# Work moved between engines in the S5 mixer (state scan rotation, input scaling, kernel-matrix load) and reordered matmul pairs in the windowed attention

A Trainium2 kernel in raw Bass, reviewed for correctness before it was run.

## The reference

~~~python
import math
import jax, jax.numpy as jnp
from jax import lax
import numpy as np
D_MODEL = 1024
BATCH = 1
SEQ = 512
DEPTH = 2
D_FF = 2816
EPS = 1e-6
A_HEADS = 8
A_KV_HEADS = 2
A_HEAD_DIM = 64
WINDOW = 128
B_HEADS = 4
B_KEY_DIM = 128
B_VAL_DIM = 128
B_CHUNK = 32
S5_GROUP = 16
S5_GROUPS = D_MODEL // S5_GROUP
S5_STATE = 64
S5_DT_MIN = 1e-3
S5_DT_MAX = 1e-1
A_Q_W = A_HEADS * A_HEAD_DIM
A_KV_W = A_KV_HEADS * A_HEAD_DIM
B_W = B_HEADS * B_KEY_DIM
MIX_SPLITS = (A_Q_W, A_Q_W + A_KV_W, A_Q_W + 2 * A_KV_W, A_Q_W + 2 * A_KV_W + B_W, A_Q_W + 2 * A_KV_W + 2 * B_W, A_Q_W + 2 * A_KV_W + 3 * B_W)
MIX_IN = A_Q_W + 2 * A_KV_W + 4 * B_W
MIX_OUT = A_Q_W + B_HEADS * B_VAL_DIM
N_EVEN = (DEPTH + 1) // 2
N_ODD = DEPTH // 2
kernel_name = 'hybrid_swa_hgrn2_s5_macaron'
def _rmsnorm(x, g):
    x32 = x.astype(jnp.float32)
    y = x32 * lax.rsqrt(jnp.mean(x32 * x32, axis=-1, keepdims=True) + EPS)
    return (y * g.astype(jnp.float32)).astype(x.dtype)
def _swiglu(h, w_in, w_out):
    gate, up = jnp.split(h @ w_in, 2, axis=-1)
    return (jax.nn.silu(gate) * up) @ w_out
def _alibi_slopes():
    s = 2.0 ** (-8.0 * np.arange(1, A_HEADS + 1) / A_HEADS)
    return jnp.asarray(s, dtype=jnp.float32).reshape(A_KV_HEADS, A_HEADS // A_KV_HEADS)
def _sliding_window_gqa(q, k, v, sinks):
    b, l, _ = q.shape
    nb = l // WINDOW
    grp = A_HEADS // A_KV_HEADS
    qb = q.reshape(b, nb, WINDOW, A_KV_HEADS, grp, A_HEAD_DIM)
    kb = k.reshape(b, nb, WINDOW, A_KV_HEADS, A_HEAD_DIM)
    vb = v.reshape(b, nb, WINDOW, A_KV_HEADS, A_HEAD_DIM)
    pad = ((0, 0), (1, 0), (0, 0), (0, 0), (0, 0))
    kw = jnp.concatenate([jnp.pad(kb[:, :-1], pad), kb], axis=2)
    vw = jnp.concatenate([jnp.pad(vb[:, :-1], pad), vb], axis=2)
    s = jnp.einsum('bnqhgd,bnkhd->bnhgqk', qb, kw, preferred_element_type=jnp.float32) * (A_HEAD_DIM ** -0.5)
    qpos = jnp.arange(WINDOW) + WINDOW
    kpos = jnp.arange(2 * WINDOW)
    dist_i = qpos[:, None] - kpos[None, :]
    in_band = (dist_i >= 0) & (dist_i < WINDOW)
    has_prev = (jnp.arange(nb)[:, None, None] > 0) | (kpos[None, None, :] >= WINDOW)
    mask = in_band[None] & has_prev
    dist = dist_i.astype(jnp.float32)
    s = s - _alibi_slopes()[:, :, None, None] * dist
    s = jnp.where(mask[None, :, None, None], s, -jnp.inf)
    sink = sinks.astype(jnp.float32).reshape(A_KV_HEADS, grp)[None, None, :, :, None, None]
    m = jnp.maximum(jnp.max(s, axis=-1, keepdims=True), sink)
    p = jnp.exp(s - m)
    denom = jnp.sum(p, axis=-1, keepdims=True) + jnp.exp(sink - m)
    o = jnp.einsum('bnhgqk,bnkhd->bnhgqd', p / denom, vw.astype(jnp.float32))
    o = o.transpose(0, 1, 4, 2, 3, 5).reshape(b, l, A_Q_W)
    return o.astype(q.dtype)
def _hgrn2(q, f_logit, i_val, g, lb):
    b, l, _ = q.shape
    nc = l // B_CHUNK
    def heads(t):
        return t.astype(jnp.float32).reshape(b, nc, B_CHUNK, B_HEADS, -1).transpose(0, 3, 1, 2, 4)
    lbh = lb.astype(jnp.float32).reshape(B_HEADS, 1, 1, B_KEY_DIM)
    f = lbh + (1.0 - lbh) * jax.nn.sigmoid(heads(f_logit))
    k = 1.0 - f
    qh = jax.nn.silu(heads(q))
    vh = heads(i_val)
    cum = jnp.cumsum(jnp.log(f), axis=3)
    q_dec = qh * jnp.exp(cum)
    k_inv = k * jnp.exp(-cum)
    k_end = k * jnp.exp(cum[:, :, :, -1:] - cum)
    causal = jnp.tril(jnp.ones((B_CHUNK, B_CHUNK), dtype=bool))
    scores = jnp.where(causal, jnp.einsum('bhnqd,bhnkd->bhnqk', q_dec, k_inv), 0.0)
    o = jnp.einsum('bhnqk,bhnkv->bhnqv', scores, vh)
    chunk_decay = jnp.exp(cum[:, :, :, -1])
    chunk_kv = jnp.einsum('bhnkd,bhnkv->bhndv', k_end, vh)
    def step(state, inp):
        dec, kv = inp
        return dec[..., None] * state + kv, state
    s0 = jnp.zeros((b, B_HEADS, B_KEY_DIM, B_VAL_DIM), jnp.float32)
    _, s_start = lax.scan(step, s0, (jnp.moveaxis(chunk_decay, 2, 0), jnp.moveaxis(chunk_kv, 2, 0)))
    o = o + jnp.einsum('bhnqd,nbhdv->bhnqv', q_dec, s_start)
    o = o.transpose(0, 2, 3, 1, 4).reshape(b, l, B_HEADS, B_VAL_DIM)
    o = o * lax.rsqrt(jnp.mean(o * o, axis=-1, keepdims=True) + EPS)
    gate = jax.nn.silu(g.astype(jnp.float32)).reshape(b, l, B_HEADS, B_VAL_DIM)
    return (o * gate).reshape(b, l, B_HEADS * B_VAL_DIM).astype(q.dtype)
def _complex_linear_combine(e1, e2):
    ar1, ai1, br1, bi1 = e1
    ar2, ai2, br2, bi2 = e2
    ar = ar2 * ar1 - ai2 * ai1
    ai = ar2 * ai1 + ai2 * ar1
    br = ar2 * br1 - ai2 * bi1 + br2
    bi = ar2 * bi1 + ai2 * br1 + bi2
    return (ar, ai, br, bi)
def _s5(u, a_re, a_im, log_step, b_re, b_im, c_re, c_im, d_skip):
    b, l, _ = u.shape
    u32 = u.astype(jnp.float32)
    lam_r = a_re.astype(jnp.float32)
    lam_i = a_im.astype(jnp.float32)
    step = jnp.exp(log_step.astype(jnp.float32))[:, None]
    mag = jnp.exp(step * lam_r)
    ab_r = mag * jnp.cos(step * lam_i)
    ab_i = mag * jnp.sin(step * lam_i)
    den = lam_r * lam_r + lam_i * lam_i
    coef_r = ((ab_r - 1.0) * lam_r + ab_i * lam_i) / den
    coef_i = (ab_i * lam_r - (ab_r - 1.0) * lam_i) / den
    br = b_re.astype(jnp.float32)
    bi = b_im.astype(jnp.float32)
    bb_r = coef_r[..., None] * br - coef_i[..., None] * bi
    bb_i = coef_r[..., None] * bi + coef_i[..., None] * br
    ug = u32.reshape(b, l, S5_GROUPS, S5_GROUP)
    bu_r = jnp.einsum('blgc,gpc->blgp', ug, bb_r)
    bu_i = jnp.einsum('blgc,gpc->blgp', ug, bb_i)
    a_shape = (1, l, S5_GROUPS, S5_STATE)
    ar = jnp.broadcast_to(ab_r[None, None], a_shape)
    ai = jnp.broadcast_to(ab_i[None, None], a_shape)
    _, _, xr, xi = lax.associative_scan(_complex_linear_combine, (ar, ai, bu_r, bu_i), axis=1)
    y = jnp.einsum('blgp,gcp->blgc', xr, c_re.astype(jnp.float32)) - jnp.einsum('blgp,gcp->blgc', xi, c_im.astype(jnp.float32))
    return y.reshape(b, l, D_MODEL) + d_skip.astype(jnp.float32) * u32
def setup_inputs(seed: int = 0) -> dict:
    key = jax.random.key(seed)
    ks = jax.random.split(key, 18)
    f32 = jnp.float32
    def nrm(k, shape, scale):
        return jax.random.normal(k, shape, f32) * scale
    n = jnp.arange(S5_STATE, dtype=f32)
    return {
        'x': nrm(ks[0], (BATCH, SEQ, D_MODEL), 1.0),
        'norm_g': 1.0 + nrm(ks[1], (DEPTH, 3, D_MODEL), 0.02),
        'ffn_w_in': nrm(ks[2], (DEPTH, 2, D_MODEL, 2 * D_FF), D_MODEL ** -0.5),
        'ffn_w_out': nrm(ks[3], (DEPTH, 2, D_FF, D_MODEL), D_FF ** -0.5),
        'mix_w_in': nrm(ks[4], (N_EVEN, D_MODEL, MIX_IN), D_MODEL ** -0.5),
        'attn_sinks': nrm(ks[5], (N_EVEN, A_HEADS), 0.5),
        'hgrn_lb': nrm(ks[6], (N_EVEN, B_HEADS * B_KEY_DIM), 0.1),
        'mix_w_out': nrm(ks[7], (N_EVEN, MIX_OUT, D_MODEL), MIX_OUT ** -0.5),
        's5_a_re': -0.5 + nrm(ks[8], (N_ODD, S5_GROUPS, S5_STATE), 0.01),
        's5_a_im': math.pi * n + nrm(ks[9], (N_ODD, S5_GROUPS, S5_STATE), 0.01),
        's5_log_step': jax.random.uniform(ks[10], (N_ODD, S5_GROUPS), f32, math.log(S5_DT_MIN), math.log(S5_DT_MAX)),
        's5_b_re': nrm(ks[11], (N_ODD, S5_GROUPS, S5_STATE, S5_GROUP), (2 * S5_GROUP) ** -0.5),
        's5_b_im': nrm(ks[12], (N_ODD, S5_GROUPS, S5_STATE, S5_GROUP), (2 * S5_GROUP) ** -0.5),
        's5_c_re': nrm(ks[13], (N_ODD, S5_GROUPS, S5_GROUP, S5_STATE), S5_STATE ** -0.5),
        's5_c_im': nrm(ks[14], (N_ODD, S5_GROUPS, S5_GROUP, S5_STATE), S5_STATE ** -0.5),
        's5_d': nrm(ks[15], (N_ODD, D_MODEL), 1.0),
        's5_w_glu': nrm(ks[16], (N_ODD, D_MODEL, 2 * D_MODEL), D_MODEL ** -0.5),
        'final_g': 1.0 + nrm(ks[17], (D_MODEL,), 0.02),
    }
def reference(x, norm_g, ffn_w_in, ffn_w_out, mix_w_in, attn_sinks, hgrn_lb, mix_w_out, s5_a_re, s5_a_im, s5_log_step, s5_b_re, s5_b_im, s5_c_re, s5_c_im, s5_d, s5_w_glu, final_g):
    lb_p = jax.nn.softmax(hgrn_lb.astype(jnp.float32), axis=0)
    lb_all = jnp.cumsum(lb_p, axis=0) - lb_p[0]
    for layer in range(DEPTH):
        x = x + 0.5 * _swiglu(_rmsnorm(x, norm_g[layer, 0]), ffn_w_in[layer, 0], ffn_w_out[layer, 0])
        h = _rmsnorm(x, norm_g[layer, 1])
        if layer % 2 == 0:
            e = layer // 2
            q_a, k_a, v_a, q_b, f_b, i_b, g_b = jnp.split(h @ mix_w_in[e], MIX_SPLITS, axis=-1)
            attn = _sliding_window_gqa(q_a, k_a, v_a, attn_sinks[e])
            rec = _hgrn2(q_b, f_b, i_b, g_b, lb_all[e])
            mix = jnp.concatenate([attn, rec], axis=-1) @ mix_w_out[e]
        else:
            o = layer // 2
            y = _s5(h, s5_a_re[o], s5_a_im[o], s5_log_step[o], s5_b_re[o], s5_b_im[o], s5_c_re[o], s5_c_im[o], s5_d[o])
            y = jax.nn.gelu(y).astype(x.dtype)
            val, gate = jnp.split(y @ s5_w_glu[o], 2, axis=-1)
            mix = val * jax.nn.sigmoid(gate)
        x = x + mix.astype(x.dtype)
        x = x + 0.5 * _swiglu(_rmsnorm(x, norm_g[layer, 2]), ffn_w_in[layer, 1], ffn_w_out[layer, 1])
    return _rmsnorm(x, final_g)
_drawn_inputs = setup_inputs
def setup_inputs(seed=0):
    import zlib
    import numpy as np
    out = dict(_drawn_inputs(seed))
    spreads = {}
    factors = {'attn_sinks': 7.79,
     's5_a_re': 8.0,
     's5_b_re': 3.256,
     's5_b_im': 3.243,
     's5_c_re': 3.238,
     's5_c_im': 3.3,
     'final_g': 2.87}
    for name, (base, spread) in spreads.items():
        noise = np.random.default_rng([zlib.crc32(name.encode()), seed]).standard_normal(out[name].shape)
        drawn = base * np.exp(spread * noise) if base else spread * noise
        out[name] = __import__('jax').numpy.asarray(drawn.astype(out[name].dtype))
    for name, factor in factors.items():
        out[name] = (out[name] * factor).astype(out[name].dtype)
    return out
~~~

## The kernel before

This version passed the check below.

Parts that the change does not touch are left out, as marked.

~~~python
from contextlib import ExitStack
import numpy as np
import concourse.bass as bass
from concourse import mybir
F32 = mybir.dt.float32
F32R = mybir.dt.float32r
I32 = mybir.dt.int32
ACT = mybir.ActivationFunctionType
ALU = mybir.AluOpType
AX = mybir.AxisListType
P = 128
EPS = 1e-6
RING = 4
LEAD = 2
CH = 32
MASKED = 1e30
POOL_CONSTS = 9
POOL_COUNT = 2
POOL_ALL = POOL_CONSTS + 2
S5_SMALL = (1, 0)
S5_KERNELS = (2, 0)
S5_SINES = (2, 1)
MK_STORES = 19
TWO_PI = 6.283185307179586
TWO_PI_PARTS = (6.28125, 0.001934051513671875, 1.2556659146e-06)
ROUND = 12582912.0
ROUND_10 = 12288.0
PI_BELOW = 3.1415925
def trunk(nc, x_t, norm_g, ffn_w_in, ffn_w_out, mix_w_in, attn_sinks, hgrn_lb, mix_w_out, s5_a_re, s5_a_im,
          s5_log_step, s5_b_re, s5_b_im, s5_bt_re, s5_bt_im, s5_c_re, s5_c_im, s5_d, s5_w_glu, final_g, out_t):
    D, T = x_t.shape
    F = ffn_w_out.shape[2]
    KD = D // P
    NT = T // P
    HALVES = 2
    KF = F // P // HALVES
    SLAB_IN, SLAB_OUT = KD * P, KF * P
    SLAB = max(SLAB_IN, SLAB_OUT)
    HEADS = attn_sinks.shape[1]
    AD = 64
    AT = HEADS * AD // P
    BH = hgrn_lb.shape[1]
    KV_W = 2 * AD
    COL_K, COL_V = HEADS * AD, HEADS * AD + KV_W
    COL_BQ = HEADS * AD + 2 * KV_W
    COL_BF, COL_BI, COL_BG = COL_BQ + BH * P, COL_BQ + 2 * BH * P, COL_BQ + 3 * BH * P
    NCH = T // CH
    CPT = P // CH
    NORMS = [0, 2, 3, 5]
    NORM_MIX, NORM_S5, NORM_FIN = 1, 4, 6
    SPLIT_NORMS = [0, 1, 2, 3, 5]
    PAIRS = s5_a_re.shape[1]
    NS = P // 2
    GC = s5_bt_re.shape[0]
    G = 2 * PAIRS
    L = P // GC
    NC = T // L
    PPB = 512 // NC
    PER = PAIRS // KD
    KIB = 1024
# ... lines 61 to 69 left out
    with ExitStack() as ctx:
# ... lines 71 to 76 left out
        def sem(name):
            return ctx.enter_context(nc.semaphore(name))
# ... lines 79 to 150 left out
        QUARTERS = 4
        GQ = G // QUARTERS
        PQ = PAIRS // QUARTERS
# ... lines 154 to 186 left out
        turn_t, o = at("turn_t", [P, PAIRS, NC], o)
        c_count, o = at("c_count", [P, NC], o)
        theta_hi, o = at("theta_hi", [P, PAIRS], o)
        theta_lo, o = at("theta_lo", [P, PAIRS], o)
        s5_bm, _ = at("s5_bm", [P, G, 2, NS], o_tmp)
        s5_c, _ = at("s5_c", [P, PAIRS, 2, L * GC], o_tmp)
        s5_t, o = at("s5_t", [P, G, P], o_h)
        rot = []
        for name in "abc":
            r, o = at("rot_" + name, [P, 2, PPB * NC], o)
            rot.append(r)
        assert o <= o_ring
        y_hi, o = at("y_hi", [P, KD, T], o_h, F32R)
        y_lo, o = at("y_lo", [P, KD, T], o, F32R)
        sig, o = at("sig", [P, 2, T], o)
        glu, o = at("glu", [P, 2, T], o)
        assert o <= o_ring
        s5_xg, _ = at("s5_xg", [P, KD, T], o_xg)
        s5_y, _ = at("s5_y", [P, KD, L, PER * GC], o_xg)
        s5_u, _ = at("s5_u", [P, G, NC], o_xg + KD * T * 4)
        sines, o = at("sines", [P, 2, PAIRS, NC], o_ring)
        decays, o = at("decays", [P, 2, PPB, NC], o)
        assert o <= o_ring + RING * SLAB * 4
        s5_x, o = at("s5_x", [P, 2, PAIRS, NC], o_ring + 2 * RING * SLAB * 4)
        assert o <= o_norm
        def dram(name, *shape):
            return nc.dram_tensor(name, shape, F32).ap()
# ... lines 214 to 220 left out
        bank = [ctx.enter_context(nc.psum_tensor(f"bank{i}", [P, 512], F32)) for i in range(8)]
# ... lines 222 to 314 left out
        decays_ready = sem("decays_ready")
        k_summed = sem("k_summed")
        k_ready = sem("k_ready")
        k_diag = sem("k_diag")
        k_stored = sem("k_stored")
        bm_loaded = [sem(f"bm_loaded{i}") for i in range(2)]
        t_loaded = sem("t_loaded")
        u_tile = sem("u_tile")
        u_stored = sem("u_stored")
        u_loaded = [sem(f"u_loaded{q}") for q in range(PAIRS // PPB)]
        row_ready = sem("row_ready")
        row_taken = sem("row_taken")
        u_ready = sem("u_ready")
        st_ready = sem("st_ready")
        st_taken = sem("st_taken")
        scanned = sem("scanned")
        x_scanned = sem("x_scanned")
        y_ready = sem("y_ready")
        y_taken_a = sem("y_taken_a")
        y_taken_d = sem("y_taken_d")
        yt_ready = sem("yt_ready")
        gelu_ready = sem("gelu_ready")
        y_hi_ready = sem("y_hi_ready")
        y_lo_ready = sem("y_lo_ready")
        glu_sig = sem("glu_sig")
# ... lines 340 to 349 left out
        MIX_COLS = [COL_BF + i * P for i in range(BH)] + [COL_BQ + i * P for i in range(BH)] \
# ... lines 351 to 355 left out
        swiglu(2)
        phase("mixer1", count=2 * KD, size=SLAB_IN)
        swiglu(3)
        total = len(sizes)
        w_in = [ffn_w_in[f // 2, f % 2].rearrange("(k p) c -> p k c", p=P) for f in range(4)]
        w_out = [ffn_w_out[f // 2, f % 2].rearrange("(k p) c -> p k c", p=P) for f in range(4)]
        w_glu = s5_w_glu.rearrange("(k p) c -> p k c", p=P)
        w_mix = mix_w_in.rearrange("(k p) c -> p k c", p=P)
        w_mix_out = mix_w_out.rearrange("(k p) c -> p k c", p=P)
        late = [s0 + i for kind, _, _, s0 in phases if kind == "mixer1" for i in range(LEAD)]
        def group(pair, g):
            return 2 * PER * (pair // PER) + PER * g + pair % PER
        def y_bank(k):
            return bank[k // 2 + QUARTERS * (k % 2)]
        def slot(s):
            return s % RING
        def arrived(s, per=1):
            return 16 * (s // RING + 1)
        def split(s):
            return RING + s + 1
        def used(s):
            return RING + s + 1
        def xg_count(n, k):
            return SPLIT_NORMS.index(n) * KD + k + 1
        STEPS = 4 * BH
        UNITS = [(n, tp, g) for n in range(NT) for tp in range(AT // 2) for g in range(2)]
        SLOPES = [2.0 ** (-8.0 * (h + 1) / HEADS) for h in range(HEADS)]
        def taken(v):
            return sum(2 if n else 1 for n, _, _ in UNITS[:v + 1])
        block = ctx.enter_context(nc.Block())
        @block.sync
        def _(sp):
# ... lines 388 to 391 left out
            for kind, f, half, s0 in phases:
# ... lines 393 to 422 left out
                elif kind == "mixer0_out":
                    for d in range(KD):
# ... lines 425 to 427 left out
                        for g in range(2):
                            sp.dma_start(dst[g * AD:(g + 1) * AD, 0:AT, :],
                                         mix_w_out[g * AT * AD:(g + 1) * AT * AD, d * P:(d + 1) * P]
                                         .rearrange("(t r) c -> r t c", r=AD)).then_inc(slab_loaded[slot(s)], 16)
                        sp.dma_start(dst[:, AT:KD, :], w_mix_out[:, AT:KD, d * P:(d + 1) * P])\
                          .then_inc(slab_loaded[slot(s)], 16)
                elif kind == "mixer1":
# ... lines 435 to 439 left out
                    for k in range(KD):
                        sp.wait_ge(u_tile, k + 1)
                        sp.dma_start(dram_u[k * P:(k + 1) * P, :], s5_xg[:, k, :]).then_inc(u_stored, 16)
                        if k % 2 == 1:
                            q = k // 2
                            sp.wait_ge(u_stored, 16 * (k + 1))
                            for j in range(L):
                                sp.dma_start(s5_u[j * GC:(j + 1) * GC, q * gq:(q + 1) * gq, :],
                                             du[j][:, q * gq:(q + 1) * gq, :]).then_inc(u_loaded[q], 16)
                    for q in range(QUARTERS):
                        sp.wait_ge(st_ready, q + 1)
                        for part in range(2):
                            sp.dma_start(s5_c[:, q * PQ:(q + 1) * PQ, part, :],
                                         dram_c[:, part, q * PQ:(q + 1) * PQ, GC:]).then_inc(c_loaded[q], 16)
                    sp.wait_ge(scanned, 2 * QUARTERS)
                    for n in range(2 * KD):
                        glu_slab(n)
# ... lines 457 to 471 left out
        def _(act):
            steps = [0]
            def split_hi(s, n, i=0):
                act.wait_ge(slab_loaded[slot(s)], in_ring(s) + i * 16)
                act.wait_ge(slab_used, s + 1 + i * RING)
                act.activation(w_hi[:, slot(s), 0:n], raw[:, slot(s), 0:n], ACT.Copy).then_inc(slab_hi, 1)
            def split_ahead(s, count):
# ... lines 479 to 500 left out
            def norm_root(n):
                if n == NORM_S5:
                    act.wait_ge(row_ready, 1)
                    act.activation(r_row[:], bank[7][:, 0:NC], ACT.Sqrt).then_inc(rms_ready, 1)
                    return
                act.wait_ge(mean_ready, n + 1)
# ... lines 507 to 512 left out
            def attention(u):
# ... lines 514 to 522 left out
                if 1 <= u <= len(UNITS):
# ... lines 524 to 526 left out
                    if v >= 2:
                        act.wait_ge(pv_done, v - 1)
                    for kt in range(0 if n else 1, 2):
                        act.activation(prob_t[:, v % 2, :, kt, :],
                                       bank[2 + v % 2][:].rearrange("p (j k q) -> p j k q", j=2, k=2)[:, :, kt, :],
                                       ACT.Copy).then_inc(pt_taken, 1)
                if u >= 2 and (u - 2) % 4 == 3:
                    n = (u - 2) // 4
                    act.wait_ge(pv_done, 4 * (n + 1))
                    act.activation(att_h[:, :, n * P:(n + 1) * P],
                                   bank[4 + n % 2][:].rearrange("p (t q) -> p t q", q=P), ACT.Copy).then_inc(att_hi, 1)
            def mixer0(s0):
                for n in range(AT + 2):
                    split_ahead(s0 + n, 1)
                act.wait_ge(slab_used, used(s0 + AT + 1))
                act.wait_ge(col_taken, 1)
                for m in range(NT):
# ... lines 544 to 600 left out
                        act.wait_ge(o_scaled, h - 1)
                    for m in range(NT):
                        if h * NT + m:
                            act.wait_ge(o_sq, h * NT + m)
                        act.activation(square_out[:], bank[2 + h % 2][:, m * P:(m + 1) * P], ACT.Square,
                                       accum_out=o_ss[:, h % 2, m:m + 1]).then_inc(o_sq, 1)
                    act.wait_ge(o_mean, h + 1)
                    act.activation(o_ss[:, h % 2, :], o_ss[:, h % 2, :], ACT.Sqrt).then_inc(o_rms, 1)
                    if h:
                        high(h - 1)
                high(BH - 1)
            def mixer1(s0):
                for q in range(QUARTERS):
                    if q == 0:
                        act.wait_ge(decays_ready, 1)
                    if q >= 2:
                        act.wait_ge(x_scanned, q - 1)
                    act.activation(decays[:, q % 2, :, 1:], rho[:, q * PQ:(q + 1) * PQ].unsqueeze(2)
                                   .broadcast_to([P, PQ, NC - 1]), ACT.Copy).then_inc(decays_ready, 1)
                def y_half(q):
                    act.wait_ge(y_ready, 2 * q + 1)
                    act.activation(s5_y[:, 2 * q, :, :].rearrange("p j (a c) -> p a j c", c=GC),
                                   y_bank(2 * q)[:].rearrange("p (a j c) -> p a j c", j=L, c=GC), ACT.Copy)\
                       .then_inc(y_taken_a, 1)
                def y_gelu(k):
# ... lines 626 to 641 left out
                for d in range(KD):
                    split_ahead(s0 + 2 * d, 2)
                    act.wait_ge(slab_used, used(s0 + 2 * d + 1))
                    if d >= 2:
                        act.wait_ge(glu_mul, d - 1)
# ... lines 647 to 663 left out
            def k_out(q):
                act.wait_ge(k_summed, q + 1)
                if q >= 2:
                    act.wait_ge(k_stored, 16 * (q - 1))
                act.activation(s5_k[:, q % 2, :, :],
                               bank[7][:, 0:KD // QUARTERS * P].rearrange("p (t c) -> p t c", c=P), ACT.Copy)\
# ... lines 670 to 724 left out
        def _(dve):
# ... lines 726 to 735 left out
            def split_lo(s, n, i=0):
                dve.wait_ge(slab_hi, s + 1 + i * RING)
                dve.tensor_tensor(w_lo[:, slot(s), 0:n], raw[:, slot(s), 0:n],
                                  w_hi[:, slot(s), 0:n].bitcast(F32), ALU.subtract).then_inc(slab_lo, 1)
            def split_ahead(s, count):
                for q in range(s + LEAD, min(s + LEAD + count, total)):
                    if q not in late:
                        split_lo(q, sizes[q])
            def norm_tile(n, k):
                if n in SPLIT_NORMS:
                    dve.wait_ge(xg_hi_ready, xg_count(n, k))
                    dve.scalar_tensor_tensor(out=xg_lo[:, k, :], in0=x[:, k, :], scalar=g_all[:, n, k:k + 1],
                                             in1=xg_hi[:, k, :].bitcast(F32), op0=ALU.mult,
                                             op1=ALU.subtract).then_inc(xg_lo_ready, 1)
                if n:
                    norm_square(n, k)
# ... lines 752 to 761 left out
            def norm_root(n):
                dve.wait_ge(norm_sum, n + 1)
                dve.tensor_scalar(rms[:], norm_ps[:], 1.0 / D, EPS, ALU.mult, ALU.add).then_inc(mean_ready, 1)
                if n == NORM_S5:
                    dve.wait_ge(rms_ready, n + 1)
                    dve.reciprocal(r_row[:], r_row[:]).then_inc(rinv_ready, 1)
                    dve.wait_ge(rinv_ready, n + 1)
                    return
                dve.wait_ge(rms_ready, n + 1)
                dve.reciprocal(rinv[:], rms[:]).then_inc(rinv_ready, 1)
                dve.wait_ge(rinv_ready, n + 1)
            def hidden(t, s, b, hi, lo, i=0, turn=0):
                dve.wait_ge(slab_used, used(s) + turn)
                dve.tensor_tensor(gate_r[:], gate_ps[b][:], rinv[:], ALU.mult).then_inc(gate_scaled, 1)
                dve.wait_ge(slab_used, used(s + 1) + turn)
                dve.wait_ge(silu_ready, t + 1 + i)
                dve.tensor_tensor(up_s[:], up_ps[b][:], silu_g[:], ALU.mult).then_inc(banks_free, 1)
                dve.wait_ge(banks_free, 2 + t + 1 + i)
                dve.tensor_tensor(hid[:], up_s[:], rinv[:], ALU.mult).then_inc(hid_ready, 1)
                dve.wait_ge(hid_hi, t + 1 + i)
                dve.tensor_tensor(lo, hid[:], hi.bitcast(F32), ALU.subtract).then_inc(hid_lo, 1)
            def s5_part(d):
                t = tiny
# ... lines 785 to 839 left out
                    dve.tensor_tensor(wi, wi, wt, ALU.add).then_inc(s5_w_ready, 1)
            def k_skip(q):
                if q == 0:
                    dve.wait_ge(d_loaded, 16)
                dve.wait_ge(k_ready, q + 1)
                for t in range(KD // QUARTERS):
                    k0 = s5_k[:, q % 2, t, 0:GC]
                    tile = q * (KD // QUARTERS) + t
                    dve.scalar_tensor_tensor(out=k0, in0=diag[:], scalar=d_col[:, tile:tile + 1], in1=k0,
                                             op0=ALU.mult, op1=ALU.add).then_inc(k_diag, 1)
            def mixer1(s0):
                dve.memset(decays[:, :, :, 0], 0.0).then_inc(decays_ready, 1)
                def scale_u(q):
                    n = 2 * PPB
                    dve.wait_ge(u_loaded[q], 16 * L)
                    u = s5_u[:, q * n:(q + 1) * n, :]
                    dve.tensor_tensor(u, u, r_row[:].unsqueeze(1).broadcast_to([P, n, NC]), ALU.mult)\
                       .then_inc(u_ready, 1)
                scale_u(0)
                scale_u(1)
                step(dve.memset(s5_x[:, :, :, 0], 0.0))
                dve.wait_ge(sines_loaded, 16)
                a, b, v = (r[:].rearrange("p w (n c) -> p w n c", c=NC) for r in rot)
                for q in range(QUARTERS):
                    ps = slice(q * PQ, (q + 1) * PQ)
                    sn, cs = sines[:, 0, ps, :], sines[:, 1, ps, :]
                    s_r, s_i = (bank[4 * part + q][:].rearrange("p (n c) -> p n c", c=NC) for part in range(2))
                    dve.wait_ge(st_ready, q + 1)
                    link(dve.tensor_tensor(a[:, 0], s_r, cs, ALU.mult))
                    link(dve.tensor_tensor(a[:, 1], s_i, cs, ALU.mult))
                    link(dve.tensor_tensor(b[:, 0], s_r, sn, ALU.mult))
                    dve.tensor_tensor(b[:, 1], s_i, sn, ALU.mult).then_inc(st_taken, 1)
                    settle()
                    dve.wait_ge(st_taken, q + 1)
                    link(dve.tensor_tensor(v[:, 0], a[:, 0], b[:, 1], ALU.add))
                    link(dve.tensor_tensor(v[:, 1], a[:, 1], b[:, 0], ALU.subtract))
                    settle()
                    dve.wait_ge(decays_ready, q + 2)
                    rho_q = decays[:, q % 2, :, :].rearrange("p n c -> p (n c)")
                    link(dve.tensor_tensor_scan(rot[0][:, 0, :], rho_q, rot[2][:, 0, :], 0.0, ALU.mult, ALU.add))
                    dve.tensor_tensor_scan(rot[0][:, 1, :], rho_q, rot[2][:, 1, :], 0.0, ALU.mult, ALU.add)\
                       .then_inc(x_scanned, 1)
                    settle()
                    if q == 0:
                        scale_u(2)
                    dve.wait_ge(x_scanned, q + 1)
                    link(dve.tensor_tensor(b, a, cs.unsqueeze(1).broadcast_to([P, 2, PQ, NC]), ALU.mult))
                    link(dve.tensor_tensor(v, a, sn.unsqueeze(1).broadcast_to([P, 2, PQ, NC]), ALU.mult))
                    settle()
                    last = slice(0, NC - 1)
                    dve.tensor_tensor(s5_x[:, 0, ps, 1:], b[:, 0, :, last], v[:, 1, :, last], ALU.subtract)\
                       .then_inc(scanned, 1)
                    dve.tensor_tensor(s5_x[:, 1, ps, 1:], v[:, 0, :, last], b[:, 1, :, last], ALU.add)\
                       .then_inc(scanned, 1)
                    dve.wait_ge(scanned, 2 * (q + 1))
                    if q == 0:
                        scale_u(3)
                def y_half(q):
                    dve.wait_ge(y_ready, 2 * q + 2)
                    dve.tensor_copy(s5_y[:, 2 * q + 1, :, :].rearrange("p j (a c) -> p a j c", c=GC),
                                    y_bank(2 * q + 1)[:].rearrange("p (a j c) -> p a j c", j=L, c=GC))\
                       .then_inc(y_taken_d, 1)
                def y_split(k):
                    gelu = (sq, ssq)[k % 2]
                    dve.wait_ge(y_hi_ready, k + 1)
                    dve.tensor_tensor(y_lo[:, k, :], gelu[:], y_hi[:, k, :].bitcast(F32), ALU.subtract)\
                       .then_inc(y_lo_ready, 1)
                y_half(0)
                for q in range(1, QUARTERS):
# ... lines 909 to 936 left out
            def attention(u):
                if u < len(UNITS):
# ... lines 939 to 941 left out
                    h0 = AT * g + 2 * tp
                    dve.wait_ge(s_ready, u + 1)
                    if u >= 2:
                        dve.wait_ge(pt_ready, u - 1)
                    for j in range(2):
# ... lines 947 to 949 left out
                        if j:
                            ins.then_inc(s_taken, 1)
                        else:
                            link(ins)
                    dve.wait_ge(s_taken, u + 1)
                    settle()
                    step(dve.tensor_reduce(max_neg[:, b, :], prob[:, b, :, k0:], AX.X, ALU.max, negate=True))
# ... lines 957 to 966 left out
            def mixer0(s0):
                step(dve.memset(carry[:], 1.0))
                link(dve.memset(carry[:].rearrange("p (c j) -> p c j", j=CH)[:, :, 0], 0.0))
                for t in range(AT):
                    split_ahead(s0 + t, 1)
                    dve.wait_ge(slab_used, used(s0 + t))
                    dve.scalar_tensor_tensor(out=a_q[:, t, :], in0=bank[t][:], scalar=AD ** -0.5, in1=rinv[:],
                                             op0=ALU.mult, op1=ALU.mult).then_inc(proj_scaled, 1)
                dve.wait_ge(col_ready, 1)
                dve.tensor_copy(r_col[:], bank[7][:, 0:NT]).then_inc(col_taken, 1)
                split_ahead(s0 + AT, 1)
                dve.wait_ge(slab_used, used(s0 + AT))
                dve.tensor_tensor(a_k[:], bank[0][:], rinv[:], ALU.mult).then_inc(proj_scaled, 1)
                split_ahead(s0 + AT + 1, 1)
                s = s0 + AT + 2
# ... lines 982 to 1049 left out
                for h in range(BH):
# ... lines 1051 to 1068 left out
                    dve.tensor_tensor(o_norm_h[:, h % 2, :, :], bank[2 + h % 2][:].rearrange("p (m v) -> p m v", v=P),
                                      ss.unsqueeze(2).broadcast_to([P, NT, P]), ALU.mult).then_inc(o_scaled, 1)
                    if h:
                        gated(h - 1)
# ... lines 1073 to 1082 left out
            for kind, f, half, s0 in phases:
# ... lines 1084 to 1098 left out
                elif kind == "out":
                    for d in range(KD):
# ... lines 1101 to 1103 left out
                        if (f, half) == S5_KERNELS and d % 2 == 1:
                            k_skip(d // 2)
                        dve.wait_ge(slab_used, used(s0 + d))
                        add = dve.scalar_tensor_tensor(out=x[:, d, :], in0=out_ps[d % 2][:], scalar=0.5,
                                                       in1=x[:, d, :], op0=ALU.mult, op1=ALU.add)
# ... lines 1109 to 1127 left out
                elif kind == "mixer0_out":
                    for d in range(KD):
                        split_ahead(s0 + d, 1)
                        dve.wait_ge(slab_used, used(s0 + d))
                        dve.tensor_tensor(x[:, d, :], out_ps[d % 2][:], x[:, d, :], ALU.add).then_inc(x_ready, 1)
                        norm_tile(NORM_MIX + 1, d)
# ... lines 1134 to 1137 left out
        def _(pe):
# ... lines 1139 to 1144 left out
            def norm(n):
                pe.wait_ge(ssq_ready, (n + 1) * KD)
                if n:
                    pe.wait_ge(mean_ready, n)
                pe.matmul(norm_ps[:], ones[:], ssq[:], start=True, stop=True).then_inc(norm_sum, 1)
            def natural(s, count, tiles, out):
                for m in tiles:
                    for k in range(KD):
                        xh = xg_hi[:, k, m * P:(m + 1) * P]
                        xl = xg_lo[:, k, m * P:(m + 1) * P]
                        wh = w_hi[:, slot(s):slot(s) + count, k * P:(k + 1) * P]
                        wl = w_lo[:, slot(s):slot(s) + count, k * P:(k + 1) * P]
                        pe.matmul(out(m), xh, wh, start=k == 0, stop=False)
                        pe.matmul(out(m), xh, wl, start=False, stop=False)
                        mm = pe.matmul(out(m), xl, wh, start=False, stop=k == KD - 1)
                return mm
            def attention(u):
                if u < len(UNITS):
                    n, tp, g = UNITS[u]
                    rows = slice(g * AD, (g + 1) * AD)
                    k0 = 0 if n else P
                    if u == 0:
                        pe.wait_ge(proj_scaled, AT + 1)
                    if u >= 2:
                        pe.wait_ge(s_taken, u - 1)
                    for j in range(2):
                        mm = pe.matmul(bank[g][:, j * 2 * P + k0:(j + 1) * 2 * P],
                                       a_q[rows, 2 * tp + j, n * P:(n + 1) * P],
                                       a_k[rows, (n - 1) * P + k0:(n + 1) * P], start=True, stop=True)
                    mm.then_inc(s_ready, 1)
                if 1 <= u <= len(UNITS):
                    v = u - 1
                    n, tp, g = UNITS[v]
                    pe.wait_ge(p_ready, 2 * (v + 1))
                    if v >= 2:
                        pe.wait_ge(pt_taken, taken(v - 2))
                    for j in range(2):
                        for kt in range(0 if n else 1, 2):
                            mm = pe.transpose(bank[2 + v % 2][:, (2 * j + kt) * P:(2 * j + kt + 1) * P],
                                              prob[:, v % 2, j, kt * P:(kt + 1) * P], ident[:])
                    mm.then_inc(pt_ready, 1)
                if u >= 2:
                    v = u - 2
                    n, tp, g = UNITS[v]
                    pe.wait_ge(pt_taken, taken(v))
                    if v == 0:
                        pe.wait_ge(nat_taken, NT)
                    if v % 4 == 0 and n >= 2:
                        pe.wait_ge(att_lo, n - 1)
                    kts = range(0 if n else 1, 2)
                    for kt in kts:
                        mm = pe.matmul(bank[4 + n % 2][g * AD:(g + 1) * AD, 2 * tp * P:2 * (tp + 1) * P]
                                       .rearrange("p (j q) -> p j q", j=2),
                                       a_v[:, n - 1 + kt, g * AD:(g + 1) * AD], prob_t[:, v % 2, :, kt, :],
                                       start=kt == kts[0], stop=kt == 1)
                    mm.then_inc(pv_done, 1)
            def mixer0(s0):
                def project(s, out):
                    pe.wait_ge(slab_lo, split(s))
                    for k in range(KD):
                        if s == s0:
                            pe.wait_ge(xg_lo_ready, xg_count(NORM_MIX, k))
                        mm = product(out, s, k, xg_hi[:, k, :], xg_lo[:, k, :], k == 0, k == KD - 1)
                    mm.then_inc(slab_used, 1)
                for t in range(AT):
                    project(s0 + t, bank[t][:])
                    if t == 1:
                        pe.wait_ge(rinv_ready, NORM_MIX + 1)
                        for m in range(NT):
                            mm = pe.matmul(bank[7][:, m:m + 1], rinv[0:1, m * P:(m + 1) * P], ones[0:1, 0:1],
# ... lines 1215 to 1218 left out
                pe.wait_ge(slab_lo, split(s0 + AT + 1))
                natural(s0 + AT + 1, 1, range(NT), lambda m: bank[4][:, m * P:(m + 1) * P]).then_inc(slab_used, 1)
                s = s0 + AT + 2
                for n in range(STEPS):
# ... lines 1223 to 1230 left out
                    else:
# ... lines 1232 to 1238 left out
                        assert slot(first) % 2 == 0
                        pe.wait_ge(slab_lo, split(first + 1))
                        def out(m):
                            return bank[6 + half][:, (m % 2) * 2 * P:(m % 2 + 1) * 2 * P].rearrange("p (a c) -> p a c", a=2)
# ... lines 1243 to 1249 left out
                def head_scores(h):
                    pe.wait_ge(b_ready, h + 1)
                    if h == 0:
                        pe.wait_ge(s_taken, len(UNITS) - 1)
                    else:
                        pe.wait_ge(sc_masked, h)
# ... lines 1256 to 1259 left out
                def head_keys(h):
                    if h:
                        pe.wait_ge(kt_taken, h)
                    else:
                        pe.wait_ge(s_taken, len(UNITS))
                    for m in range(NT):
                        t = slice(m * P, (m + 1) * P)
# ... lines 1267 to 1282 left out
                def head_output(h):
# ... lines 1284 to 1288 left out
                    else:
                        pe.wait_ge(pt_taken, taken(len(UNITS) - 1))
                    for m in range(NT):
                        pe.matmul(ob[:, m * P:(m + 1) * P], scores[:, h % 2, m, :], v[:, m, :], start=m == 0,
# ... lines 1293 to 1341 left out
                mm.then_inc(k_summed, 1)
            def mixer1(s0):
                pe.wait_ge(mean_ready, NORM_S5 + 1)
                m3 = rms[0:1, :].rearrange("p (c j) -> p j c", j=L)
                pe.wait_ge(pool_const, POOL_ALL)
                for j in range(L):
                    mm = pe.matmul(bank[7][:, 0:NC], r_sel[:, (L - 1 - j) * GC:(2 * L - 1 - j) * GC], m3[:, j, :],
                                   start=j == 0, stop=j == L - 1)
                mm.then_inc(row_ready, 1)
                pe.wait_ge(bm_loaded[0], 16)
                pe.wait_ge(bm_loaded[1], 16)
                for b in range(PAIRS // PPB):
                    pe.wait_ge(u_ready, b + 1)
                    for part in range(2):
                        for a in range(PPB):
                            for g in range(2):
                                pair = b * PPB + a
                                mm = pe.matmul(bank[4 * part + b][g * NS:(g + 1) * NS, a * NC:(a + 1) * NC],
                                               s5_bm[:, 2 * pair + g, part, :], s5_u[:, group(pair, g), :],
                                               start=True, stop=True)
                    mm.then_inc(st_ready, 1)
                pe.wait_ge(t_loaded, 16 * L)
                def within(q):
                    pe.wait_ge(st_taken, q + 1)
                    for i in range(2):
# ... lines 1367 to 1373 left out
                def from_states(q):
                    pe.wait_ge(c_loaded[q], 16 * 2)
                    pe.wait_ge(scanned, 2 * (q + 1))
                    for turn in range(2):
                        for a in range(PER):
# ... lines 1379 to 1414 left out
                for d in range(KD):
                    if d >= 2:
                        pe.wait_ge(glu_mul, d - 1)
                    for part, out in enumerate((gate_ps[d % 2], up_ps[d % 2])):
                        s = s0 + 2 * d + part
                        pe.wait_ge(slab_lo, split(s))
                        for k in range(KD):
                            if d == 0 and part == 0:
                                pe.wait_ge(y_lo_ready, k + 1)
                            mm = product(out[:], s, k, y_hi[:, k, :], y_lo[:, k, :], k == 0, k == KD - 1)
                        mm.then_inc(slab_used, 1)
            pe.wait_ge(ones_set, 1)
            for kind, f, half, s0 in phases:
                t0 = (HALVES * f + half) * KF
                if kind == "in":
                    def tile(t, n, i=0, turn=0):
                        pe.wait_ge(banks_free, t0 + t + 1 + i)
                        for part, out in enumerate((gate_ps[t % 2], up_ps[t % 2])):
                            s = s0 + 2 * t + part
                            pe.wait_ge(slab_lo, split(s) + turn)
                            for k in range(KD):
                                if n is not None and part == 0:
                                    pe.wait_ge(xg_lo_ready, xg_count(n, k))
                                mm = product(out[:], s, k, xg_hi[:, k, :], xg_lo[:, k, :], k == 0, k == KD - 1)
                            mm.then_inc(slab_used, 1)
                            if n is not None and part == (n == 0):
                                norm(n)
# ... lines 1442 to 1445 left out
                elif kind == "out":
                    for d in range(KD):
# ... lines 1448 to 1454 left out
                        for k in range(KF):
                            if d == 0:
                                pe.wait_ge(hid_lo, t0 + k + 1)
                            mm = product(out_ps[d % 2][:], s, k, h_hi[:, k, :], h_lo[:, k, :], k == 0, k == KF - 1)
                        mm.then_inc(slab_used, 1)
                        if (f, half) == S5_SMALL and d == KD - 2:
                            w_turn()
# ... lines 1462 to 1487 left out
        def _(pool):
# ... lines 1489 to 1617 left out
            def load_c(q):
                for part in range(2):
                    pool.dma_start(s5_cq[:, q % 2, part, :, :],
                                   dram_c[:, part, q * PQ:(q + 1) * PQ, 0:L * GC]).then_inc(cq_loaded[q % 2], 16)
            load_c(0)
            load_c(1)
            for q in range(QUARTERS):
                pool.wait_ge(k_diag, n * (q + 1))
                pool.dma_start(dk[:, q * n:(q + 1) * n, (L - 1) * GC:], s5_k[:, q % 2, :, :]).then_inc(k_stored, 16)
                pool.wait_ge(k_stored, 16 * (q + 1))
                if q + 2 < QUARTERS:
                    load_c(q + 2)
# ... lines 1630 to 1651 left out
            pool.tensor_scalar(turn_s[:], turn_s[:], PI_BELOW, -PI_BELOW, ALU.min, ALU.max).then_inc(turns_ready, 1)
            for part, turn in enumerate((turn_s, turn_c)):
                pool.wait_ge(sines_ready, part + 1)
                store(dram_sines[:, part, :], turn[:].rearrange("p a c -> p (a c)"))
            kept()
            early = GQ
            pool.dma_start(s5_bm[:, early:, :, :], dram_bm[:, early:, :, :]).then_inc(bm_loaded[0], 16)
            pool.wait_ge(hid_lo, 3 * HALVES * KF)
            pool.dma_start(s5_bm[:, 0:early, :, :], dram_bm[:, 0:early, :, :]).then_inc(bm_loaded[1], 16)
            first = next(s0 for k, _, _, s0 in phases if k == "mixer1")
            pool.wait_ge(slab_lo, split(first - 1))
            pool.dma_start(sines[:].rearrange("p w a c -> p w (a c)"), dram_sines).then_inc(sines_loaded, 16)
            pool.wait_ge(slab_used, used(first - 1))
            for q in range(QUARTERS):
                pool.wait_ge(u_loaded[q], 16 * L)
            dk = dram_k.rearrange("(g c) n -> c g n", c=GC)
            for j in range(L):
                pool.dma_start(s5_t[j * GC:(j + 1) * GC, :, :], dk[:, :, (L - 1 - j) * GC:(2 * L - 1 - j) * GC])\
                    .then_inc(t_loaded, 16)
def layouts(inputs):
    a = {k: np.asarray(v) for k, v in inputs.items()}
    d = a["x"].shape[2]
    groups, states, gc = a["s5_b_re"].shape[1:]
    pairs, kd = groups // 2, d // P
    def features(v):
        return v.reshape(-1, P).T
    per = pairs // kd
    def by_state(v):
        return v[0].reshape(kd, 2, per, states).transpose(1, 3, 0, 2).reshape(2 * states, pairs)
    def b_by_state(v):
        return v[0].reshape(kd, 2, per, states, gc).transpose(1, 3, 0, 2, 4).reshape(2 * states, pairs, gc)
# ... lines 1683 to 1698 left out
def kernel(**inputs):
# ... lines 1700 to 1703 left out
    for name, v in layouts(inputs):
        v = np.ascontiguousarray(v)
        arrays[name] = v
        args.append(nc.dram_tensor(name, v.shape, mybir.dt.from_np(v.dtype), kind="ExternalInput").ap())
    tokens, d = np.asarray(inputs["x"]).shape[1:]
    args.append(nc.dram_tensor("out_t", (d, tokens), F32, kind="ExternalOutput").ap())
# ... lines 1710 to 1713 left out
~~~

## The change

The change takes work off the VectorE critical path of the S5 mixer. GpSimd now scales input quarters 2 and 3 and does the last combine into `s5_x`, reading rotated products that VectorE leaves in a new buffer `turned`. The loads of `s5_t` move from the GpSimd queue to the ScalarE queue. In attention, TensorE issues the two head groups of a pair back to back, so that score matmuls fall on different row tiles and value matmuls on different column tiles and can overlap.

~~~diff
--- before.py
+++ after.py
@@ -195,8 +195,9 @@
         for name in "abc":
             r, o = at("rot_" + name, [P, 2, PPB * NC], o)
             rot.append(r)
         assert o <= o_ring
+        turned, _ = at("turned", [P, 2, 2, PPB * NC], o_ring + RING * SLAB * 4)
         y_hi, o = at("y_hi", [P, KD, T], o_h, F32R)
         y_lo, o = at("y_lo", [P, KD, T], o, F32R)
         sig, o = at("sig", [P, 2, T], o)
         glu, o = at("glu", [P, 2, T], o)
@@ -323,9 +324,11 @@
         u_stored = sem("u_stored")
         u_loaded = [sem(f"u_loaded{q}") for q in range(PAIRS // PPB)]
         row_ready = sem("row_ready")
         row_taken = sem("row_taken")
-        u_ready = sem("u_ready")
+        u_ready = [sem(f"u_ready{q}") for q in range(QUARTERS)]
+        x_zeroed = sem("x_zeroed")
+        rotated = sem("rotated")
         st_ready = sem("st_ready")
         st_taken = sem("st_taken")
         scanned = sem("scanned")
         x_scanned = sem("x_scanned")
@@ -364,8 +367,14 @@
         w_mix_out = mix_w_out.rearrange("(k p) c -> p k c", p=P)
         late = [s0 + i for kind, _, _, s0 in phases if kind == "mixer1" for i in range(LEAD)]
         def group(pair, g):
             return 2 * PER * (pair // PER) + PER * g + pair % PER
+        def scale_u(engine, q):
+            n = 2 * PPB
+            engine.wait_ge(u_loaded[q], 16 * L)
+            u = s5_u[:, q * n:(q + 1) * n, :]
+            engine.tensor_tensor(u, u, r_row[:].unsqueeze(1).broadcast_to([P, n, NC]), ALU.mult)\
+                  .then_inc(u_ready[q], 1)
         def y_bank(k):
             return bank[k // 2 + QUARTERS * (k % 2)]
         def slot(s):
             return s % RING
@@ -609,8 +618,16 @@
                     if h:
                         high(h - 1)
                 high(BH - 1)
             def mixer1(s0):
+                act.wait_ge(k_stored, 16 * QUARTERS)
+                act.wait_ge(slab_used, used(s0 - 1))
+                for q in range(QUARTERS):
+                    act.wait_ge(u_loaded[q], 16 * L)
+                dk = dram_k.rearrange("(g c) n -> c g n", c=GC)
+                for j in range(L):
+                    act.dma_start(s5_t[j * GC:(j + 1) * GC, :, :], dk[:, :, (L - 1 - j) * GC:(2 * L - 1 - j) * GC])\
+                        .then_inc(t_loaded, 16)
                 for q in range(QUARTERS):
                     if q == 0:
                         act.wait_ge(decays_ready, 1)
                     if q >= 2:
@@ -848,17 +865,12 @@
                     dve.scalar_tensor_tensor(out=k0, in0=diag[:], scalar=d_col[:, tile:tile + 1], in1=k0,
                                              op0=ALU.mult, op1=ALU.add).then_inc(k_diag, 1)
             def mixer1(s0):
                 dve.memset(decays[:, :, :, 0], 0.0).then_inc(decays_ready, 1)
-                def scale_u(q):
-                    n = 2 * PPB
-                    dve.wait_ge(u_loaded[q], 16 * L)
-                    u = s5_u[:, q * n:(q + 1) * n, :]
-                    dve.tensor_tensor(u, u, r_row[:].unsqueeze(1).broadcast_to([P, n, NC]), ALU.mult)\
-                       .then_inc(u_ready, 1)
-                scale_u(0)
-                scale_u(1)
-                step(dve.memset(s5_x[:, :, :, 0], 0.0))
+                scale_u(dve, 0)
+                scale_u(dve, 1)
+                dve.memset(s5_x[:, :, :, 0], 0.0).then_inc(x_zeroed, 1)
+                dve.wait_ge(x_zeroed, 1)
                 dve.wait_ge(sines_loaded, 16)
                 a, b, v = (r[:].rearrange("p w (n c) -> p w n c", c=NC) for r in rot)
                 for q in range(QUARTERS):
                     ps = slice(q * PQ, (q + 1) * PQ)
@@ -879,22 +891,17 @@
                     link(dve.tensor_tensor_scan(rot[0][:, 0, :], rho_q, rot[2][:, 0, :], 0.0, ALU.mult, ALU.add))
                     dve.tensor_tensor_scan(rot[0][:, 1, :], rho_q, rot[2][:, 1, :], 0.0, ALU.mult, ALU.add)\
                        .then_inc(x_scanned, 1)
                     settle()
-                    if q == 0:
-                        scale_u(2)
                     dve.wait_ge(x_scanned, q + 1)
-                    link(dve.tensor_tensor(b, a, cs.unsqueeze(1).broadcast_to([P, 2, PQ, NC]), ALU.mult))
-                    link(dve.tensor_tensor(v, a, sn.unsqueeze(1).broadcast_to([P, 2, PQ, NC]), ALU.mult))
-                    settle()
-                    last = slice(0, NC - 1)
-                    dve.tensor_tensor(s5_x[:, 0, ps, 1:], b[:, 0, :, last], v[:, 1, :, last], ALU.subtract)\
-                       .then_inc(scanned, 1)
-                    dve.tensor_tensor(s5_x[:, 1, ps, 1:], v[:, 0, :, last], b[:, 1, :, last], ALU.add)\
-                       .then_inc(scanned, 1)
-                    dve.wait_ge(scanned, 2 * (q + 1))
-                    if q == 0:
-                        scale_u(3)
+                    if q:
+                        dve.wait_ge(scanned, 2 * q)
+                    b2, v2 = (turned[:, i].rearrange("p w (n c) -> p w n c", c=NC) for i in range(2))
+                    dve.tensor_tensor(b2, a, cs.unsqueeze(1).broadcast_to([P, 2, PQ, NC]), ALU.mult)\
+                       .then_inc(rotated, 1)
+                    dve.tensor_tensor(v2, a, sn.unsqueeze(1).broadcast_to([P, 2, PQ, NC]), ALU.mult)\
+                       .then_inc(rotated, 1)
+                    dve.wait_ge(rotated, 2 * (q + 1))
                 def y_half(q):
                     dve.wait_ge(y_ready, 2 * q + 2)
                     dve.tensor_copy(s5_y[:, 2 * q + 1, :, :].rearrange("p j (a c) -> p a j c", c=GC),
                                     y_bank(2 * q + 1)[:].rearrange("p (a j c) -> p a j c", j=L, c=GC))\
@@ -1158,21 +1165,23 @@
                         pe.matmul(out(m), xh, wl, start=False, stop=False)
                         mm = pe.matmul(out(m), xl, wh, start=False, stop=k == KD - 1)
                 return mm
             def attention(u):
-                if u < len(UNITS):
-                    n, tp, g = UNITS[u]
-                    rows = slice(g * AD, (g + 1) * AD)
+                if u < len(UNITS) and u % 2 == 0:
+                    n, tp, _ = UNITS[u]
                     k0 = 0 if n else P
                     if u == 0:
                         pe.wait_ge(proj_scaled, AT + 1)
-                    if u >= 2:
-                        pe.wait_ge(s_taken, u - 1)
+                    else:
+                        pe.wait_ge(s_taken, u)
                     for j in range(2):
-                        mm = pe.matmul(bank[g][:, j * 2 * P + k0:(j + 1) * 2 * P],
-                                       a_q[rows, 2 * tp + j, n * P:(n + 1) * P],
-                                       a_k[rows, (n - 1) * P + k0:(n + 1) * P], start=True, stop=True)
-                    mm.then_inc(s_ready, 1)
+                        for g in range(2):
+                            rows = slice(g * AD, (g + 1) * AD)
+                            mm = pe.matmul(bank[g][:, j * 2 * P + k0:(j + 1) * 2 * P],
+                                           a_q[rows, 2 * tp + j, n * P:(n + 1) * P],
+                                           a_k[rows, (n - 1) * P + k0:(n + 1) * P], start=True, stop=True)
+                            if j:
+                                mm.then_inc(s_ready, 1)
                 if 1 <= u <= len(UNITS):
                     v = u - 1
                     n, tp, g = UNITS[v]
                     pe.wait_ge(p_ready, 2 * (v + 1))
@@ -1182,23 +1191,25 @@
                         for kt in range(0 if n else 1, 2):
                             mm = pe.transpose(bank[2 + v % 2][:, (2 * j + kt) * P:(2 * j + kt + 1) * P],
                                               prob[:, v % 2, j, kt * P:(kt + 1) * P], ident[:])
                     mm.then_inc(pt_ready, 1)
-                if u >= 2:
-                    v = u - 2
-                    n, tp, g = UNITS[v]
-                    pe.wait_ge(pt_taken, taken(v))
+                if u >= 3 and u % 2 == 1:
+                    v = u - 3
+                    n, tp, _ = UNITS[v]
+                    pe.wait_ge(pt_taken, taken(v + 1))
                     if v == 0:
                         pe.wait_ge(nat_taken, NT)
                     if v % 4 == 0 and n >= 2:
                         pe.wait_ge(att_lo, n - 1)
                     kts = range(0 if n else 1, 2)
                     for kt in kts:
-                        mm = pe.matmul(bank[4 + n % 2][g * AD:(g + 1) * AD, 2 * tp * P:2 * (tp + 1) * P]
-                                       .rearrange("p (j q) -> p j q", j=2),
-                                       a_v[:, n - 1 + kt, g * AD:(g + 1) * AD], prob_t[:, v % 2, :, kt, :],
-                                       start=kt == kts[0], stop=kt == 1)
-                    mm.then_inc(pv_done, 1)
+                        for g in range(2):
+                            mm = pe.matmul(bank[4 + n % 2][g * AD:(g + 1) * AD, 2 * tp * P:2 * (tp + 1) * P]
+                                           .rearrange("p (j q) -> p j q", j=2),
+                                           a_v[:, n - 1 + kt, g * AD:(g + 1) * AD], prob_t[:, g, :, kt, :],
+                                           start=kt == kts[0], stop=kt == 1)
+                            if kt == 1:
+                                mm.then_inc(pv_done, 1)
             def mixer0(s0):
                 def project(s, out):
                     pe.wait_ge(slab_lo, split(s))
                     for k in range(KD):
@@ -1350,9 +1361,9 @@
                 mm.then_inc(row_ready, 1)
                 pe.wait_ge(bm_loaded[0], 16)
                 pe.wait_ge(bm_loaded[1], 16)
                 for b in range(PAIRS // PPB):
-                    pe.wait_ge(u_ready, b + 1)
+                    pe.wait_ge(u_ready[b], 1)
                     for part in range(2):
                         for a in range(PPB):
                             for g in range(2):
                                 pair = b * PPB + a
@@ -1660,15 +1671,19 @@
             pool.dma_start(s5_bm[:, 0:early, :, :], dram_bm[:, 0:early, :, :]).then_inc(bm_loaded[1], 16)
             first = next(s0 for k, _, _, s0 in phases if k == "mixer1")
             pool.wait_ge(slab_lo, split(first - 1))
             pool.dma_start(sines[:].rearrange("p w a c -> p w (a c)"), dram_sines).then_inc(sines_loaded, 16)
-            pool.wait_ge(slab_used, used(first - 1))
+            pool.wait_ge(rinv_ready, NORM_S5 + 1)
+            for q in (2, 3):
+                scale_u(pool, q)
+            b, v = (turned[:, i].rearrange("p w (n c) -> p w n c", c=NC) for i in range(2))
+            last = slice(0, NC - 1)
+            pool.wait_ge(x_zeroed, 1)
             for q in range(QUARTERS):
-                pool.wait_ge(u_loaded[q], 16 * L)
-            dk = dram_k.rearrange("(g c) n -> c g n", c=GC)
-            for j in range(L):
-                pool.dma_start(s5_t[j * GC:(j + 1) * GC, :, :], dk[:, :, (L - 1 - j) * GC:(2 * L - 1 - j) * GC])\
-                    .then_inc(t_loaded, 16)
+                ps = slice(q * PQ, (q + 1) * PQ)
+                pool.wait_ge(rotated, 2 * (q + 1))
+                tt(s5_x[:, 0, ps, 1:], b[:, 0, :, last], v[:, 1, :, last], ALU.subtract).then_inc(scanned, 1)
+                tt(s5_x[:, 1, ps, 1:], v[:, 0, :, last], b[:, 1, :, last], ALU.add).then_inc(scanned, 1)
 def layouts(inputs):
     a = {k: np.asarray(v) for k, v in inputs.items()}
     d = a["x"].shape[2]
     groups, states, gc = a["s5_b_re"].shape[1:]
~~~

## The check

The check is the build for the chip, then a run in the instruction-level simulator with its race detector on. The run must end, and the outputs must be finite and agree with the reference within bounds. The ways it can end:

A. it passes
B. a data race: two accesses to the same memory (SBUF, PSUM or DRAM) that nothing orders, a PSUM bank conflict among them
C. a semaphore race: a wait that different increments can meet, or an increment or clear that is not ordered with a wait and can change what the wait sees
D. deadlock or hang: instructions wait on each other for ever, whether the build finds the cycle, the simulator stops, or the run times out
E. NaN or inf turns up in an output or on the way
F. wrong values: finite, but they differ from the reference by more than the check allows
G. a read of memory that was never written or still holds another tile's data, or an access out of bounds
H. the build refuses the kernel: no space, an operand or instruction that the hardware rules do not allow, or a check of the builder such as low-precision accumulation
I. the chip stops the program with an error

## The review, before the run

Numbers used: KD=8, PAIRS=32, NC=64, PPB=PQ=8, L=8, QUARTERS=4, 16 attention units, unit u = 4n+2tp+g.

**Value matmuls (least trusted).** For n>0 the order is now kt0/g0 (start), kt0/g1 (start), kt1/g0, kt1/g1. Two accumulation groups are therefore open in `bank[4 + n % 2]` at once. The g=0 group writes partitions 0–63 and g=1 writes 64–127, on the same columns. The Trainium skill's PSUM page says a starting matmul clears written-bits only in the quadrants it writes, so g=1's start leaves g=0's bits set and kt1/g0 still adds. A simulator that cleared the whole bank would give wrong values here.

**Attention counts.**
- Scores at even u wait `s_taken >= u`, so both banks are free. The later `p_ready` wait in the same call is stronger, so no new cycle arises.
- `s_ready` rises on j=1 for g=0, then for g=1. That matches `s_ready, u + 1` on VectorE, and the two groups use different banks.
- Values run at u=3,5,…,17 for v=0,2,…,14, which gives 16 `pv_done`. Attention call 17 already existed for unit 15.
- ScalarE at unit v+2 needs `pv_done >= v+1`. TensorE supplies it at u=v+3, after the transposes of v+2, and it needs only `taken(v+1)`. No deadlock.
- `prob_t[:, g]` equals the old `v % 2`, since v is even.
- The `att_lo` wait still falls at v=8 and v=12.

**`turned`.** It is 8192 bytes at the second ring area, which is 22528 bytes long, between `sines`/`decays` and `s5_x`.
- VectorE first writes it after waiting for the last `slab_used` of the previous out phase.
- GpSimd reads after `rotated >= 2*(q+1)`, and VectorE rewrites only after `scanned >= 2*q`.
- New weight slabs load only after `sp.wait_ge(scanned, 2 * QUARTERS)`. ScalarE's splits of them follow those loads, and the first two slabs are in `late`.

**Sines and decays reuse.** VectorE's last read of `sines` increments `rotated`, GpSimd then increments `scanned`, and SP waits for that. The scans finish before the rotation through `x_scanned`. Safe.

**`rot` buffers.** `a` is rewritten only after `dve.wait_ge(rotated, 2 * (q + 1))`. `b` and `v` are no longer read after the scan.

**`s5_x`.** The memset raises `x_zeroed`, GpSimd waits on it, and TensorE waits on `scanned`. The removed `slab_used` wait on GpSimd is covered through VectorE. Quarters are disjoint.

**`s5_u`.** Per-quarter `u_ready[b]` gets one increment each: 0 and 1 from VectorE, 2 and 3 from GpSimd. GpSimd waits `rinv_ready >= 5`, which is `r_row`'s reciprocal, and `u_loaded[q]`. Groups 16b to 16b+15 are exactly quarter b. ScalarE's read of `bank[7]` precedes `rinv_ready`, so TensorE's b=3 write there is ordered.

**`s5_t` on ScalarE.** `used(s0 - 1)` guards the hidden-activation area. `k_stored >= 64` matches four stores of 16, and `t_loaded` reaches 128. `u_loaded` depends on SP and the previous phase only, so ScalarE cannot block itself. The leading zero columns of `dram_k` are stored in code not shown. They are ordered if GpSimd waited for that store before its `k_stored` DMAs, which is likely because `load_c` already needs earlier stores to have landed.

**Other waits.** GpSimd reaches the combine after two scalings that wait on loads and on `rinv_ready`, and VectorE raises `x_zeroed` and `rotated` to 2 before q=1, so VectorE's `scanned >= 2` at q=1 is met.

**Operands.** GpSimd touches only SBUF here. The combine shapes are [128,8,63]; the broadcast `r_row` is a zero stride. `tt` is defined out of view and must return an instruction. Five extra semaphores should fit.

**Numerics.** The same fp32 products and sums are computed, in the same order per element.

Chances: A 83%, B 6%, C 2%, D 3%, E 1%, F 3%, G 0.5%, H 1%, I 0.5%.

Forecast: A

## The result

The version passed the check.

## Which parts matter

Each of these was run through the same check:

- the change without its part at lines 1162 to 1174 (from `if u < len(UNITS):`) of the kernel before: passed the check

## Why

The version passed, and one leave-out run passed as well. That second run took out the score pairing at lines 1162 to 1174 of the kernel before. The rest of the change, with the paired value matmuls, therefore does not depend on that pairing. No other part was left out in a run, so the arguments below rest on the code and on these two passes. The slips named are not run.

**Value matmuls.** For n above 0, two accumulation groups are open at once in `bank[4 + n % 2]`. They write `g * AD:(g + 1) * AD`, partitions 0–63 and 64–127, so they share no 32-partition quadrant. The start of g=1 leaves the written-bits of g=0 alone, and the kt=1 matmul of g=0 still adds. Had both groups used one quadrant, the second start would have cleared the first group's bits and the kt=0 part would have been lost.

The counts hold too. `pe.wait_ge(pt_taken, taken(v + 1))` covers both units of the pair, and `mm.then_inc(pv_done, 1)` runs once per g, 16 in all. ScalarE's wait for `v - 1` frees `prob_t` slot 0 at the g=0 increment and slot 1 at the g=1 increment. Keeping `taken(v)` would have let g=1 read its slot while ScalarE wrote it. Keeping `v % 2` as the index would have given slot 0 to both groups, since v is now even. One increment per pair would have starved ScalarE.

**Score matmuls.** In call u, with u even, TensorE waits for `s_taken` to reach u. The units it waits for had their scores issued in earlier calls. The two groups go to `bank[0]` and `bank[1]`.

**`u_ready`.** Quarters 0 and 1 are raised by VectorE, and 2 and 3 by GpSimd. With the old single counter, `b + 1` could have been met by another quarter's increment. One semaphore per quarter, each with one increment, closes that.

**`turned`.** VectorE writes and GpSimd reads. Each trip GpSimd waits for `rotated` at `2 * (q + 1)`. From the second trip on, VectorE waits `dve.wait_ge(scanned, 2 * q)` before writing again. In both cases the value is every increment that can have happened by then, so no later increment can stand in for a missing one. Without the `scanned` wait, the products of trip 1 could overwrite those of trip 0 while GpSimd read them.

Its 8192 bytes lie in the second ring area of 22528. TensorE's earlier reads there end before the `slab_used` wait VectorE makes in the preceding out phase. New slabs come only after `sp.wait_ge(scanned, 2 * QUARTERS)`.

**`s5_x`.** Column 0 is zeroed by VectorE, but the `scanned` count that TensorE waits on is now raised by GpSimd. `pool.wait_ge(x_zeroed, 1)` before the first combine carries that order to TensorE's `scanned` wait.

**`r_row` and `bank[7]`.** `pool.wait_ge(rinv_ready, NORM_S5 + 1)` orders GpSimd's read after the reciprocal. It also puts ScalarE's read of `bank[7]` before TensorE's b=3 write there, through `u_ready[3]`; TensorE's earlier wait on `u_ready[0]` carries that order too, from VectorE.

**`s5_t`.** The loads left the queue of the engine that stored the kernel matrix, so `act.wait_ge(k_stored, 16 * QUARTERS)` was added. Four stores of 16 make 64. The `slab_used` and `u_loaded` waits moved with the loads.

The evidence does not settle which of these waits are strictly needed. How earlier stores to `dram_k` are ordered lies in lines left out; the race detector's silence is the support there.

## On a chip

The paired value matmuls rest on the PSUM page of the Trainium skill, which reports accumulation groups in different quadrants of one bank as independent on trn2 and allows different column tiles to write one bank at once; the pass itself does not show it on silicon. VectorE and GpSimd instructions that each read two SBUF tensors can block each other on the shared read port, which the skill's SBUF page describes as the later one waiting until the first finishes. Whether the change is faster is shown by nothing here.

## The review in hindsight

The forecast was right. The deciding step was on the value matmuls: "The g=0 group writes partitions 0–63 and g=1 writes 64–127, on the same columns", followed by the rule that a start clears bits only in the quadrants it writes. The count for `pv_done` was worked out, the waits on `rotated` and `scanned` were set out, and they hold.

Two points were thin. On `u_ready[b]` the review gives the increments but does not say that a single counter raised by two engines could have been met by the wrong quarter's increment, which the split rules out. On `dram_k` it calls the order of the leading columns "likely"; those lines are left out, so it could go no further.

## What to carry to other kernels

When work moves from one engine to another, list every order the old engine's program order gave for free, and find the semaphore that now carries it, including orders that reach a third engine. When a counter gains a second incrementing engine, check for each wait that the other engine's increment cannot meet it early. One semaphore per item, waits that ask for every increment possible so far, and increments ordered between the engines, as with `decays_ready` here, are ways to arrange that. When accumulation groups are interleaved in one PSUM bank, check that their outputs share no 32-partition quadrant before relying on a start flag in each. When units are paired, check again the slot index, the release count and the wait value for both members.
